# A change to a kernel

A Trainium2 kernel in raw Bass. Each change is traced through the code before it is run; then its result is given, and at the end why.

## The inputs

From the reference program:

~~~python
D_MODEL = 1024
BATCH = 1
SEQ = 1024
DEPTH = 1
GRID_W = 64
CTX_LEN = 256
N_MIXERS = 3
MIX_SHORTCONV = 0
MIX_HYENA = 1
MIX_ATTN = 2
CONV_W = 3
EPS = 1e-6
HY_ORDER = 2
HY_EMB = 33
HY_BANDS = (HY_EMB - 1) // 2
HY_FILTER_HIDDEN = 64
HY_FAST_DECAY = 0.3
HY_SLOW_DECAY = 1.5
HY_TARGET = 1e-2
HEAD_DIM = 128
N_Q_HEADS = D_MODEL // HEAD_DIM
N_KV_HEADS = 2
Q_PER_KV = N_Q_HEADS // N_KV_HEADS
AXIS_DIM = HEAD_DIM // 2
ROPE_THETA = 10000.0
Q_BLOCK = 128
N_EXPERTS = 16
EC_CAPACITY_FACTOR = 2
D_EXPERT = D_MODEL
CHUNK = 64
D_MLSTM = D_MODEL // 2
D_POOL = D_MODEL - D_MLSTM
N_HEADS = 4
HEAD_DIM_2 = D_MLSTM // N_HEADS
CONV_WIDTH = 4
POOL_WINDOWS = (2, 4, 8, 16)
N_POOL_GROUPS = len(POOL_WINDOWS)
POOL_GROUP_DIM = D_POOL // N_POOL_GROUPS
N_EXPERT_GROUPS = 4
EXPERTS_PER_GROUP = 8
N_EXPERTS_2 = N_EXPERT_GROUPS * EXPERTS_PER_GROUP
TOP_K = 2
D_EXPERT_2 = D_MODEL // 2
MOE_BLOCK = 128
COL_U = 0
COL_V = COL_U + D_MLSTM
COL_O = COL_V + D_MLSTM
def setup_inputs(seed=0):
    out = dict(first_inputs(seed))
    for name, value in second_inputs(seed + 1).items():
        if name != "x":
            out[name + "_2"] = value
    return out
def setup_inputs(seed=0):
    import zlib
    import numpy as np
    out = dict(_drawn_inputs(seed))
    spreads = {}
    factors = {'conv_b_2': 2.721,
     'b_igate_2': 64.0,
     'mlstm_norm_g_2': 4.834,
     'b_pool_2': 2.708,
     'b_router_group_2': 12.265,
     'b_router_expert_2': 4.507,
     'final_g_2': 7.713}
    for name, (base, spread) in spreads.items():
        noise = np.random.default_rng([zlib.crc32(name.encode()), seed]).standard_normal(out[name].shape)
        drawn = base * np.exp(spread * noise) if base else spread * noise
        out[name] = jnp.asarray(drawn.astype(out[name].dtype))
    for name, factor in factors.items():
        out[name] = (out[name] * factor).astype(out[name].dtype)
    return out
~~~

## The kernel

This version passes the check below. Parts that the changes do not touch are left out, as marked.

~~~python
from contextlib import ExitStack
import concourse.bass as bass
from concourse import mybir
from concourse.alu_op_type import AluOpType as ALU
F32 = mybir.dt.float32
F32R = mybir.dt.float32r
U32 = mybir.dt.uint32
ACT = mybir.ActivationFunctionType
AX = mybir.AxisListType.X
P = 128
D = 1024
T = 1024
# ... lines 13 to 21 left out
E2 = 32
F2 = 512
NR2 = 4 + E2
SEMS = """
    h2_done x1_done var2 rstd2 h2_out y_ready zs_hi tr2 h2T_ready sq2 zs_lo
    rt_done wait_passed ada_done split_done z_done m1_lo hy_done pool_out m2_y final_done consts
# ... lines 28 to 63 left out
def build(nc, ctx, io, out, room):
# ... lines 65 to 84 left out
    ident = sb("ident", [P, P])
# ... lines 86 to 98 left out
    ps = ctx.enter_context(nc.psum_tensor("ps", [P, 8, 512], F32))
# ... lines 100 to 143 left out
    hidH = sb("hidH", [P, KD, P], F32R, moe)
    hidL = sb("hidL", [P, KD, P], F32R, moe)
# ... lines 146 to 202 left out
    ys = [xz[:, 2 + u, :] for u in range(2)]
    sg = xz[:, 4, :]
    hid = xz[:, 5, :]
# ... lines 206 to 208 left out
    S = {}
    for name in SEMS.split():
        S[name] = ctx.enter_context(nc.semaphore(name))
    lines = [
# ... lines 213 to 233 left out
        [("m1_xT_lo", 2 * E1), ("m2_xT_lo", 2 * (E2 + 1 + NOVF))],
        [("m1_silu", 2 * E1), ("m2_silu", E2), ("ov_silu", NOVF)],
        [("m1_hid", 2 * E1), ("m2_hid", E2), ("ov_hid", 2 * NOVF)],
        [("m1_hT", 2 * E1), ("m2_hT", E2), ("ov_hT", 2 * NOVF)],
        [("m1_hT_hi", 2 * E1), ("m2_hT_hi", E2), ("ov_h", 2 * NOVF)],
        [("m1_hT_lo", 2 * E1), ("m2_hT_lo", E2), ("ov_l", 2 * NOVF)],
        [("m2_y", E2 - 1), ("ov_y", NOVF)],
# ... lines 241 to 257 left out
    past = {}
# ... lines 259 to 287 left out
    SPLITS1, ADAS1 = 3 * KD + KD, 2 * KD + 4 * KD + 6 * KD
    used1 = [-(-(SPLITS1 - s) // SPLIT_RING) for s in range(SPLIT_RING)]
    used1 += [-(-(ADAS1 - s) // ADA_RING) for s in range(ADA_RING)] + [0] * (RING - SPLIT_RING - ADA_RING)
    def split_landed(eng, q, m):
        eng.wait_ge(ring_in[m % SPLIT_RING], 16 * (q + m // SPLIT_RING + 1))
    def ada_landed(eng, q, a):
        eng.wait_ge(ring_in[SPLIT_RING + a % ADA_RING], 16 * (q + a // ADA_RING + 1))
    def m1_landed(eng, e, c):
        eng.wait_ge(ring_in[c % RING], 16 * (used1[c % RING] + 2 * e + c // RING + 1))
    def settle(eng):
        eng.sem_inc(S["wait_passed"])
    def static(q):
        return isinstance(q, int)
    def entry_bank(g):
        return 4 + g % 4 if g < 12 else 6 + g % 2
    def m1_waits(q, r, m):
        return not (static(q) and 2 * q + r == 0 and m < WSETS)
    w_in1 = io["sc_w_in"].rearrange("(k p) n -> p k n", p=P)
    w_out1 = io["sc_w_out"].rearrange("(k p) n -> p k n", p=P)
    ada1 = io["ada_w"].rearrange("(k p) n -> p k n", p=P)
    ada2 = io["ada_w_2"].rearrange("(k p) n -> p k n", p=P)
    moe_g, moe_u, moe_d = (io[n].rearrange("e (k p) n -> e p k n", p=P)
                           for n in ("moe_w_gate", "moe_w_up", "moe_w_down"))
    x_tiles = io["x"].rearrange("(t p) d -> p t d", p=P)
    x1_tiles = x1_dram.rearrange("(t p) d -> p t d", p=P)
    h2_tiles = h2_dram.rearrange("(t p) d -> p t d", p=P)
    w_in2, w_out2 = (io[n].rearrange("(k p) n -> p k n", p=P) for n in ("w_in_2", "w_out_2"))
    m2_g, m2_u = (io[n].rearrange("e (p k) n -> e p (k n)", p=P) for n in ("w_expert_gate_2", "w_expert_up_2"))
    m2_d = io["w_expert_down_2"].rearrange("e (k p) n -> e p k n", p=P)
    x3_tiles = x3_dram.rearrange("(t p) d -> p t d", p=P)
    h4_tiles = h4_dram.rearrange("(t p) d -> p t d", p=P)
    FIRST_O, FIRST_P = 2 * F2, 3 * F2 + 8
    WINDOWS = (2, 4, 8, 16)
    D2_RING = 4
    def d2_at(m):
        return (m % D2_RING, m // D2_RING) if m < 20 else (m - 16, 0)
    d2_uses = [sum(d2_at(m)[0] == s for m in range(24)) for s in range(RING)]
    used2 = [u + 2 * E1 + d2_uses[s] for s, u in enumerate(used1)]
    def m2_at(q, r, c):
        if static(q):
            s = 2 * q + r
            n = c if s == 0 else 12 * s - 4 + c - (8 if s == E2 else 0)
# ... lines 330 to 335 stand in the diff
        with eng.Fori(1, E2 // 2 - 1) as q:
            for r in range(2):
                body(q, r)
        for s in range(E2 - 2, E2 + 1):
            body(s // 2, s % 2)
    def overflow_blocks(eng, overflow):
        eng.wait_ge(S["ov_known"], 1 + past["ov_known"])
        blocks = eng.value_load(oexp_u[0:1, NOVF:NOVF + 1], min_val=0, max_val=NOVF)
        with eng.If(blocks > 0):
            with eng.Fori(0, NOVF) as b:
                with eng.If(blocks > b):
                    overflow(b)
        return blocks
    one_rows = [ring[:, 2 * t, :] for t in range(6)] + [xz[:, 6, :], sg]
    two_rows = [ring[:, 2 * t + 1, :] for t in range(6)] + [xz[:, 7, :], hid]
    x_rows = [(mH, mL)[t // WSETS][:, t % WSETS, :].bitcast(F32) for t in range(NT)]
    row_at = [{}, {}]
    at = [0, 0]
    for b, name, n in ((0, "c", 8), (0, "c_2", 8), (0, "ada_b", 48), (0, "norm_g", 16), (0, "norm1_g_2", 8),
                       (0, "norm2_g_2", 8), (0, "sc_conv", 24), (1, "ada_b_2", 48), (1, "conv_w_2", 16),
                       (1, "conv_b_2", 4), (1, "mlstm_norm_g_2", 4), (1, "mlstm_skip_2", 4), (1, "b_pool_2", 4),
                       (1, "pool_scale_2", 4), (1, "final_g_2", 8)):
        row_at[b][name] = (at[b], n)
        at[b] += n
    def col(name, j, n=1):
        b = 0 if name in row_at[0] else 1
        return cols[:, b, bass.ds(row_at[b][name][0] + j, n)]
    @block.sync
    def _(sp):
        def ada_chunk(src, q, a, k, j, first=False):
            if not first:
                sp.wait_ge(S["ada_done"], 4 * q + a - ADA_RING + 1)
                if not static(q):
                    settle(sp)
            sp.dma_start(ring[:, SPLIT_RING + a % ADA_RING, :],
                         src[:, k, bass.ds(D * j, D)]).then_inc(ring_in[SPLIT_RING + a % ADA_RING], 16)
        def split_chunk(src, q, m, n, first=False):
            if not first:
                sp.wait_ge(S["split_done"], 6 * q + m - SPLIT_RING + 1)
                if not static(q):
                    settle(sp)
            slot = ring[:, m % SPLIT_RING, :]
            sp.dma_start(slot.rearrange("p (k n) -> p k n", n=n) if n < D else slot,
                         src).then_inc(ring_in[m % SPLIT_RING], 16)
        def in_chunks(q, r):
            for p, part in enumerate((1, 2, 0)):
                split_chunk(w_in1[:, :, bass.ds((2 * q + r) * P + part * D, P)], q, 3 * r + p, P,
                            first=static(q) and q == 0)
        for a in range(ADA_RING):
            ada_chunk(ada1, 0, a, a % KD, a // KD, first=True)
        for a in range(ADA_RING, 12):
            ada_chunk(ada1, 0, a, a % KD, a // KD)
        split_chunk(w_in1[:, :, D:D + P], 0, 0, P, first=True)
        for a in range(12, 16):
            ada_chunk(ada1, 0, a, a % KD, a // KD)
        for p, part in ((1, 2), (2, 0)):
            split_chunk(w_in1[:, :, part * D:part * D + P], 0, p, P, first=True)
# ... lines 393 to 447 left out
        for m in range(4, 16):
            first = (0, FIRST_P, FIRST_O)[(m - 4) // 4] + (m % 4) * P
            d2_chunk(m, w_in2[:, :, first:first + P], P)
# ... lines 451 to 495 left out
    def _(pool):
        pool.memset(ones[:], 1.0).then_inc(S["consts"], 1)
        pool.memset(ident[:], 0.0).then_inc(S["consts"], 1)
        pool.memset(neghalf[:], -0.5).then_inc(S["consts"], 1)
        pool.wait_ge(S["consts"], 3)
        pool.affine_select(out=ident[:], in_=ident[:], compare_op=ALU.not_equal, fill=1.0, base=0,
# ... lines 502 to 573 left out
        def add_rows(q, r):
# ... lines 575 to 579 left out
            pool.indirect_dma_start(out=x1_dram, in_=ys[r], in_offset=None, compute_op=ALU.add,
# ... lines 581 to 619 left out
        def pool_sums(g):
            own, dst = tA[:], xz[:, 4 + g, :]
            pool.wait_ge(S["d2_out"], 5 + g)
            src, span = own, 1
# ... lines 624 to 629 left out
        def pool_difference(g, src):
            own, dst = tA[:], xz[:, 4 + g, :]
            step(pool.tensor_tensor(edge[:], src[:, 0:16], invc[:, g, :], ALU.mult))
            step(pool.tensor_scalar(dst, src, 1.0 / WINDOWS[g], None, ALU.mult))
            step(pool.tensor_tensor(dst, dst, own, ALU.subtract))
            pool.tensor_tensor(dst[:, 0:16], edge[:], own[:, 0:16], ALU.subtract).then_inc(S["branch"], 1)
# ... lines 636 to 678 left out
        def weigh_rows(r, col):
            pool.tensor_copy(tok_out[r][:], row_of[:, col]).then_inc(S["m2_row"], 1)
            pool.tensor_tensor(ys[r], ys[r], gate_ffn_row[:], ALU.mult).then_inc(S["m2_row"], 1)
        def scatter_rows(r, row):
            return pool.indirect_dma_start(out=x3_dram, in_=ys[r], in_offset=None, compute_op=ALU.add,
                                           out_offset=bass.IndirectOffsetOnAxis(ap=row[:, 0:1], axis=0),
                                           bounds_check=T - 1, oob_is_err=False)
        def add_y(q, r):
            e = 2 * q + r
            pool.wait_ge(S["m2_y"], e + 1)
# ... lines 689 to 733 left out
    def _(act):
        act.wait_ge(S["rows_zero"], 1)
        def row_load(b, name):
            first, n = row_at[b][name]
            act.dma_start(rows[first:first + n, b, :], io[name]).then_inc(
# ... lines 739 to 763 left out
        def normed_row1(t):
            act.wait_ge(S["rstd_ready"], t // 4 + 1)
            act.activation(xz[:, t, :], xz[:, t, :], ACT.Copy, scale=stat[:, 2, t:t + 1]).then_inc(S["xn_done"], 1)
        def split_hi(q, m, dst, freed=None):
# ... lines 768 to 770 left out
            act.activation(dst, ring[:, m % SPLIT_RING, :], ACT.Copy).then_inc(S["split_hi"], 1)
# ... lines 772 to 775 left out
        def token_hi(g):
            half, c = g // KD, g % KD
            bank = (1, 3, 5, 6)[g % 4]
            act.wait_ge(S["tr_ready"], g + 1)
            if g % 2:
                if g >= 3:
                    act.wait_ge(S["tr_lo"], g - 1)
                act.activation(vtmp[:, 1, :], ps[:, bank, :], ACT.Identity, bias=mod[:, 0, c:c + 1],
                               scale=gain[:, 0, c:c + 1]).then_inc(S["mid_tr"], 1)
            act.activation(hH[:, c, half * 512:half * 512 + 512], ps[:, bank, :], ACT.Identity,
# ... lines 786 to 804 left out
        def f_step(q, r):
# ... lines 806 to 809 left out
            act.activation(gate_c[:].rearrange("p (a b) -> p a b", a=2), ps[:, 0:2, :],
                           ACT.Copy).then_inc(S["c_copied"], 1)
# ... lines 812 to 816 left out
        def row_copy(b):
            act.wait_ge(S["row_tr" + b], 1 + past["row_tr" + b])
            act.activation(rowsT[:], ps[0:32, 6, 0:P], ACT.Copy).then_inc(S["row_copied" + b], 1)
        row_copy("")
        act.wait_ge(S["z_done"], KD)
        def output_stage(b):
            def token_slice(q, r):
# ... lines 824 to 826 left out
                act.activation(zsH[:, r, :, :], xz[:, :, bass.ds(t * P, P)], ACT.Copy).then_inc(S["zs_hi" + b], 1)
# ... lines 828 to 833 left out
            def o_step(q, r):
# ... lines 835 to 837 left out
                if not (static(q) and s == 0):
                    act.wait_ge(S["tr2" + b], s + past["tr2" + b])
                    act.activation(h2T[:].rearrange("p (a b) c -> p a (b c)", a=2), ps[:, 4:6, :],
                                   ACT.Copy).then_inc(S["h2T_ready" + b], 1)
# ... lines 842 to 852 left out
        def m1_split(e, m, waits):
# ... lines 854 to 856 left out
            act.activation(mH[:, m % WSETS, :], ring[:, m % RING, :], ACT.Copy).then_inc(S["m1_hi"], 1)
        def x_hi(e, r, j):
            act.wait_ge(S["m1_xT"], 2 * e + j + 1)
            act.activation(xsH[:, r, 4 * j:4 * j + 4, :].rearrange("p a b -> p (a b)"), ps[:, 6 + j, :],
                           ACT.Copy).then_inc(S["m1_xT_hi"], 1)
# ... lines 862 to 865 left out
        def m1_step(q, r):
            e = 2 * q + r
            for m in range(24):
# ... lines 869 to 872 left out
                if m == 19 or m == 23:
                    j = m // 23
                    act.wait_ge(S["m1_hT"], 2 * e + j + 1)
                    act.activation(hidH[:, 4 * j:4 * j + 4, :].rearrange("p a b -> p (a b)"), ps[:, 2 * j, :],
                                   ACT.Copy).then_inc(S["m1_hT_hi"], 1)
# ... lines 878 to 882 left out
        def d2_hi(m):
# ... lines 884 to 888 left out
            act.activation(dst, ring[:, s, :], ACT.Copy).then_inc(S["d2_hi"], 1)
# ... lines 890 to 894 left out
        for g in range(2):
            act.activation(w_ifH[:, :, 32 * g:32 * g + 4], w_if[:, :, 4 * g:4 * g + 4], ACT.Copy).then_inc(S["if_hi"], 1)
# ... lines 897 to 917 left out
        for i, t in enumerate((4, 6, 0, 2)):
            act.wait_ge(S["v_mm"], 2 * i + 1)
            act.activation(vt[:, t, :, 0:P], ps[:, t, :].rearrange("p (h d) -> p h d", h=4),
                           ACT.Copy).then_inc(S["v_even"], 1)
# ... lines 922 to 941 left out
        def intra_sums(h):
            if h:
                act.wait_ge(S["hn_tr"], h)
            for group, chunks in enumerate(((0, 3), (3, 6), (6, 8))):
                act.wait_ge(S["pv"], 3 * h + group + 1)
                lo, hi = chunks
                act.activation(num[:, lo:hi, :], ps[:, 4 + 2 * (group % 2), 0:(P + 1) * (hi - lo)].rearrange(
                    "p (a b) -> p a b", a=hi - lo), ACT.Copy).then_inc(S["intra_out"], 1)
# ... lines 950 to 952 left out
        def head_inputs(h):
            act.wait_ge(S["q_mm"], h + 1)
            act.activation(qT[h % 2].rearrange("p (a b) -> p a b", a=2), ps[:, 4:6, :], ACT.Copy,
                           scale=P ** -0.5).then_inc(S["q_out"], 1)
            act.wait_ge(S["k_mm"], h + 1)
            act.activation(kT.rearrange("p (a b) -> p a b", a=2), ps[:, 6:8, :], ACT.Copy).then_inc(S["k_out"], 1)
            act.wait_ge(S["kt_mm"], h + 1)
            act.wait_ge(S["small_exp"], h + 1)
            for j in range(NT):
                ins = act.activation(kw[:, P * j:P * j + P], ps[:, 4 + j // 4, (j % 4) * P:(j % 4 + 1) * P], ACT.Copy,
                                     scale=sm[:, h % 2, 0, j:j + 1])
            ins.then_inc(S["kw_out"], 1)
        for i in range(12):
            m, pair, n = 4 + i, ps[:, 2 * (i % 2):2 * (i % 2) + 2, :], i + 1
            act.wait_ge(S["d2_part"], m + 1 + past["d2_part"])
            if i < 8:
                if i:
                    act.wait_ge(S["branch"], i)
                act.activation(tA[:].rearrange("p (a b) -> p a b", a=2), pair, ACT.Copy).then_inc(S["d2_out"], 1)
            else:
                act.wait_ge(S["branch"], 8)
                if i >= 10:
                    act.wait_ge(S["hy_done"], i - 9)
                og = (tA, tB)[i % 2]
                act.activation(og[:].rearrange("p (a b) -> p a b", a=2), pair, ACT.Sigmoid).then_inc(S["d2_out"], 1)
            if 6 + i < 16:
                d2_hi(6 + i)
            if i == 0:
                gates()
            if i < 4:
                act.wait_ge(S["branch"], i + 1)
                act.activation(xz[:, i, :], xz[:, i, :], ACT.Silu, bias=col("conv_b_2", i)).then_inc(S["uc_ready"], 1)
            if i == 2:
                floor()
            if 0 <= n - 5 < 4:
                intra_sums(n - 5)
                squares(n - 5)
            if 0 <= n - 3 < 4:
                weights_exp(n - 3)
            if 0 <= n - 3 < 4:
                head_inputs(n - 3)
        act.wait_ge(S["hy_done"], 4)
        act.wait_ge(S["pool_out"], 4)
        output_stage("_2")
        act.wait_ge(S["route2_a"], 1 + past["route2_a"])
        act.activation(cand[:, :, 0:4], cand[:, :, 0:4], ACT.Exp).then_inc(S["route2_exp"], 1)
        act.wait_ge(S["route2_b"], 1 + past["route2_b"])
        act.activation(r2[:, 5, :], r2[:, 5, :], ACT.Exp).then_inc(S["route2_exp"], 1)
        act.dma_start(final_row[:], io["final_g_2"].rearrange("a b -> (a b)").partition_broadcast(P)
                      ).then_inc(S["final_in"], 16)
        def m2_hi(q, r, c):
            n, slot, wset, turn = m2_at(q, r, c)
            act.wait_ge(ring_in[slot], 16 * (used2[slot] + turn + 1))
            if not (static(q) and n < WSETS):
                act.wait_ge(S["m2_used"], n - WSETS + 1 + past["m2_used"])
            act.activation(mH[:, wset, :], ring[:, slot, :], ACT.Copy).then_inc(S["m2_hi"], 1)
        def x_hi2(e, r, j):
            act.wait_ge(S["m2_xT"], 2 * e + j + 1 + past["m2_xT"])
            act.activation(xsH[:, r, 4 * j:4 * j + 4, :].rearrange("p a b -> p (a b)"), ps[:, 7 - j, :],
                           ACT.Copy).then_inc(S["m2_xT_hi"], 1)
        def y_copy(q, r):
# ... lines 1014 to 1020 stand in the diff
        act.wait_ge(S["rows_known"], 1)
        def m2_step(q, r):
            s = 2 * q + r
            for c in range(12):
                if static(q) and s == 0 and c >= 8:
                    break
                if c == 1 and not (static(q) and s == 0):
# ... lines 1028 to 1038 stand in the diff
                if not (static(q) and s == E2 and c < 8):
                    m2_hi(q, r, c)
            if static(q) and s == 0:
                for j in range(2):
                    x_hi2(1, 1, j)
        m2_steps(act, m2_step)
        def overflow(b):
            used, hi = past["m2_used"] + 12 * E2, past["m2_xT_hi"] + 2 * E2
            for c in range(12):
                if c == 6:
                    act.wait_ge(S["m2_used"], 12 * b + used)
                    act.wait_ge(m2_out[0], 16 * b + 16 * (E2 // 2) + XS_PAST)
                    settle(act)
                    act.activation(ys[0].rearrange("p (a b) -> p a b", a=2), ps[:, 4:6, :], ACT.Copy,
                                   scale=slot_w[:, bass.ds(b + (E2 - 1), 1)]).then_inc(S["ov_y"], 1)
                if c == 9:
                    act.wait_ge(S["m2_used"], 12 * b + 4 + used)
                    act.activation(sg[:, 0:512], ps[:, 0, :], ACT.Silu).then_inc(S["ov_silu"], 1)
                act.wait_ge(ring_in[c], 16 * b + 16 * (used2[c] + E2 + 1))
                act.wait_ge(S["m2_used"], 12 * b + c - WSETS + 1 + used)
                act.activation(mH[:, c % WSETS, :], ring[:, c, :], ACT.Copy).then_inc(S["m2_hi"], 1)
            for j in range(2):
                act.wait_ge(S["ov_hT"], 2 * b + j + 1 + past["ov_hT"])
                act.activation(hidH[:, 2 * j:2 * j + 2, :].rearrange("p a b -> p (a b)"), ps[:, 6 + j, 0:256],
                               ACT.Copy).then_inc(S["ov_h"], 1)
            for j in range(2):
                act.wait_ge(S["m2_xT"], 2 * b + 2 * E2 + 2 + j + 1 + past["m2_xT"])
                act.activation(xsH[:, 0, 4 * j:4 * j + 4, :].rearrange("p a b -> p (a b)"), ps[:, 2 + j, :],
                               ACT.Copy).then_inc(S["m2_xT_hi"], 1)
        overflow_blocks(act, overflow)
        for t in range(NT):
            act.wait_ge(x_in[t], 48)
            act.activation(two_rows[t], x_rows[t], ACT.Square,
                           accum_out=stat[:, 8, t:t + 1]).then_inc(S["sq_final"], 1)
    @block.vector
    def _(dve):
        steps = Steps(dve, S["dve_steps"])
        dve.memset(rows[:], 0.0).then_inc(S["rows_zero"], 1)
        steps.mark(dve.memset(cv[:], 0.0))
        def ada_sum(q, a, k, first, silu_col, acc=acc):
            ada_landed(dve, q, a)
            slot = ring[:, SPLIT_RING + a % ADA_RING, :]
            if first:
# ... lines 1082 to 1091 left out
        def variances1(half):
            own = slice(4 * half, 4 * half + 4)
            dve.wait_ge(S["sq_done"], 4 * half + 4)
            dve.tensor_scalar(stat[:, 1, own], stat[:, 0, own], 1.0 / D, EPS, ALU.mult, ALU.add).then_inc(S["var_ready"], 1)
# ... lines 1096 to 1105 left out
        for half in range(2):
            at = slice(512 * half, 512 * half + 512)
# ... lines 1108 to 1121 left out
        def token_lo(g):
# ... lines 1123 to 1132 left out
            at_g = (slice(None), c, slice(half * 512, half * 512 + 512))
# ... lines 1134 to 1240 left out
        for half in range(2):
            own = slice(4 * half, 4 * half + 4)
            dve.tensor_tensor(aff2[:, :, half, :], aff[:, own, :],
                              smax[:, 2, own].unsqueeze(2).to_broadcast([P, NT // 2, E1]), ALU.mult
# ... lines 1245 to 1247 left out
        for i in range(CAP1 // 8):
            best = slice(8 * i, 8 * i + 8)
# ... lines 1250 to 1286 left out
        def y_out(q, r):
# ... lines 1288 to 1291 left out
            dve.scalar_tensor_tensor(out=ys[r].rearrange("p (a b) -> p a b", a=2), in0=ps[:, 4:6, :],
# ... lines 1293 to 1295 left out
        def m1_step(q, r):
            e = 2 * q + r
            for m in range(24):
# ... lines 1299 to 1304 left out
                if m == 13 or m == 21:
                    n = m // 21
                    dve.wait_ge(S["m1_silu"], 2 * e + n + 1)
                    dve.tensor_tensor(hid[:, 512 * n:512 * n + 512], sg[:, 512 * n:512 * n + 512], ps[:, 2 + n, :],
                                      ALU.mult).then_inc(S["m1_hid"], 1)
                if m == 19 or m == 23:
                    j = m // 23
                    dve.wait_ge(S["m1_hT_hi"], 2 * e + j + 1)
                    part = hidH[:, 4 * j:4 * j + 4, :].rearrange("p a b -> p (a b)")
                    dve.tensor_tensor(hidL[:, 4 * j:4 * j + 4, :].rearrange("p a b -> p (a b)"), ps[:, 2 * j, :],
# ... lines 1315 to 1325 left out
        def variances(half):
            own = slice(4 * half, 4 * half + 4)
            dve.wait_ge(S["sq_done_2"], 4 * half + 4 + past["sq_done_2"])
            dve.tensor_scalar(stat[:, 1, own], stat[:, 0, own], 1.0 / D, EPS, ALU.mult, ALU.add).then_inc(S["var_ready_2"], 1)
# ... lines 1330 to 1339 left out
        for g in range(2):
            dve.wait_ge(S["if_hi"], g + 1)
            at_g = (slice(None), slice(None), slice(32 * g, 32 * g + 4))
# ... lines 1343 to 1347 left out
        for g in range(16):
# ... lines 1349 to 1359 left out
            at_g = (slice(None), c, slice(half * 512, half * 512 + 512))
# ... lines 1361 to 1466 left out
        def pool_back(g):
            bank = 4 + 2 * (g % 2)
            dve.wait_ge(S["pool_mm"], g + 1)
            dve.tensor_scalar(xz[:, 4 + g, :].rearrange("p (a b) -> p a b", a=2), ps[:, bank:bank + 2, :],
# ... lines 1471 to 1588 left out
            dve.tensor_tensor(in_slot[:, NT * i:NT * i + NT, :], iota_s[:].unsqueeze(1).to_broadcast([P, NT, P]),
                              by_expert(place[:, 0, i, :], P), ALU.is_equal).then_inc(S["onehots"], 1)
        step(dve.tensor_tensor(oblk[:], cnt[:, 2, :].unsqueeze(1).to_broadcast([P, NOVF, E2]),
                               iota_b[:].unsqueeze(2).to_broadcast([P, NOVF, E2]), ALU.is_le))
        step(dve.tensor_reduce(oexp[:], oblk[:], AX, ALU.add))
        step(dve.tensor_scalar(oexp[:], oexp[:], float(E2 - 1), None, ALU.min))
        step(dve.tensor_copy(oexp_u[:, 0:NOVF], oexp[:]))
        dve.tensor_copy(oexp_u[:, NOVF:NOVF + 1], cnt[:, 2, E2 - 1:E2]).then_inc(S["ov_known"], 1)
        dve.wait_ge(S["tok_tr"], 1 + past["tok_tr"])
        steps.mark(dve.memset(tokc[:, NBLK:NBLK + 1], 0))
        table = ps[:, 2, 0:3 * (NBLK + 1)].rearrange("p (c b) -> p c b", c=3)[:, :, 0:NBLK]
        step(dve.tensor_copy(tokc[:, 0:NBLK], table[:, 0, :]))
        def tokens2(e, r):
            dve.tensor_copy(tok_in[r][:], tokc[:, bass.ds(e, 1)]).then_inc(S["m2_tok"], 1)
        def m2_lo(q, r, c):
            n, slot, wset, _ = m2_at(q, r, c)
            dve.wait_ge(S["m2_hi"], n + 1 + past["m2_hi"])
            dve.tensor_tensor(mL[:, wset, :], ring[:, slot, :], mH[:, wset, :].bitcast(F32),
                              ALU.subtract).then_inc(S["m2_lo"], 1)
        def x_lo2(e, r, j):
            dve.wait_ge(S["m2_xT_hi"], 2 * e + j + 1 + past["m2_xT_hi"])
            part = xsH[:, r, 4 * j:4 * j + 4, :].rearrange("p a b -> p (a b)")
            dve.tensor_tensor(xsL[:, r, 4 * j:4 * j + 4, :].rearrange("p a b -> p (a b)"), ps[:, 7 - j, :],
                              part.bitcast(F32), ALU.subtract).then_inc(S["m2_xT_lo"], 1)
        def hidden(e, r):
            dve.wait_ge(S["m2_silu"], e + 1 + past["m2_silu"])
            half = slice(512 * r, 512 * r + 512)
            dve.tensor_tensor(hid[:, half], sg[:, half], ps[:, 2 * r + 1, :], ALU.mult).then_inc(S["m2_hid"], 1)
        tokens2(0, 0)
        tokens2(1, 1)
        dve.tensor_copy(slot_w[:], table[:, 1, :]).then_inc(S["rows_known"], 1)
        step(dve.tensor_scalar(slot_t[:, 0, :], table[:, 2, :], -1.0, 1.0, ALU.mult, ALU.add))
        step(dve.scalar_tensor_tensor(out=slot_t[:, 1, :], in0=slot_t[:, 0, :], scalar=float(T), in1=table[:, 0, :],
                                      op0=ALU.mult, op1=ALU.add))
        dve.tensor_copy(row_of[:], slot_t[:, 1, :]).then_inc(S["rows_known"], 1)
        for j in range(2):
            x_lo2(0, 0, j)
        def m2_step(q, r):
            s = 2 * q + r
            if not (static(q) and s + 2 > E2):
                dve.wait_ge(S["m2_xT"], 2 * s + 2 + past["m2_xT"])
                tokens2(s + 2, r)
# ... lines 1631 to 1645 stand in the diff
                for j in range(2):
                    x_lo2(1, 1, j)
        m2_steps(dve, m2_step)
        def overflow(b):
            hi = past["m2_hi"] + 12 * E2
            dve.wait_ge(S["m2_xT"], 2 * b + 2 * E2 + 2 + past["m2_xT"])
            dve.tensor_copy(otok[:], tokc[:, bass.ds(b + (E2 + 1), 1)]).then_inc(S["ov_tok"], 1)
            for c in range(12):
                dve.wait_ge(S["m2_hi"], 12 * b + c + 1 + hi)
                dve.tensor_tensor(mL[:, c % WSETS, :], ring[:, c, :], mH[:, c % WSETS, :].bitcast(F32),
                                  ALU.subtract).then_inc(S["m2_lo"], 1)
            dve.wait_ge(S["ov_silu"], b + 1 + past["ov_silu"])
            dve.wait_ge(S["m2_used"], 12 * b + 12 * E2 + 8 + past["m2_used"])
            for j in range(2):
                half = slice(256 * j, 256 * j + 256)
                dve.tensor_tensor(hid[:, half], sg[:, half], ps[:, 1, half], ALU.mult).then_inc(S["ov_hid"], 1)
            for j in range(2):
                dve.wait_ge(S["ov_h"], 2 * b + j + 1 + past["ov_h"])
                part = hidH[:, 2 * j:2 * j + 2, :].rearrange("p a b -> p (a b)")
                dve.tensor_tensor(hidL[:, 2 * j:2 * j + 2, :].rearrange("p a b -> p (a b)"), ps[:, 6 + j, 0:256],
                                  part.bitcast(F32), ALU.subtract).then_inc(S["ov_l"], 1)
            for j in range(2):
                dve.wait_ge(S["m2_xT_hi"], 2 * b + 2 * E2 + 2 + j + 1 + past["m2_xT_hi"])
                part = xsH[:, 0, 4 * j:4 * j + 4, :].rearrange("p a b -> p (a b)")
                dve.tensor_tensor(xsL[:, 0, 4 * j:4 * j + 4, :].rearrange("p a b -> p (a b)"), ps[:, 2 + j, :],
                                  part.bitcast(F32), ALU.subtract).then_inc(S["m2_xT_lo"], 1)
        blocks = overflow_blocks(dve, overflow)
        dve.wait_ge(S["m2_used"], 12 * blocks + 12 * E2 + past["m2_used"])
        settle(dve)
        dve.wait_ge(m2_out[1], 16 * (E2 // 2 - 1) + XS_PAST)
        last_at = bass.ds(blocks + (E2 - 1), 1)
        steps.mark(dve.tensor_copy(last_tok[:], row_of[:, last_at]))
        dve.scalar_tensor_tensor(out=ys[1].rearrange("p (a b) -> p a b", a=2), in0=ps[:, 4:6, :],
                                 scalar=slot_w[:, last_at], in1=gate_ffn_row[:].rearrange("p (a b) -> p a b", a=2),
                                 op0=ALU.mult, op1=ALU.mult).then_inc(S["last_y"], 1)
        def variance(t):
            dve.wait_ge(S["sq_final"], t + 1 + past["sq_final"])
            dve.tensor_scalar(stat[:, 9, t:t + 1], stat[:, 8, t:t + 1], 1.0 / D, EPS, ALU.mult,
                              ALU.add).then_inc(S["var_final"], 1)
        def finish(t):
            dve.wait_ge(S["rstd_final"], t + 1 + past["rstd_final"])
            dve.scalar_tensor_tensor(out=one_rows[t], in0=x_rows[t], scalar=stat[:, 10, t:t + 1], in1=final_row[:],
# ... lines 1688 to 1695 left out
    def _(pe):
        def three(outs, high, low, rhs, start, stop):
            for o, (rh, rl) in zip(outs, rhs):
                pe.matmul(o, high, rh, start=start, stop=False)
                pe.matmul(o, high, rl, start=False, stop=False)
            for o, (rh, _) in zip(outs, rhs):
                last = pe.matmul(o, low, rh, start=False, stop=stop)
            return last
# ... lines 1704 to 1710 left out
        pe.transpose(ps[:, 6, 0:16], rows[0:16, 0, :], ident[0:16, 0:16]).then_inc(S["cols_tr"], 1)
        def token_transposes1(g):
# ... lines 1713 to 1716 left out
            for j in range(4):
                last = pe.transpose(ps[:, (1, 3, 5, 6)[g % 4], j * P:(j + 1) * P], xz[:, 4 * half + j, c * P:(c + 1) * P],
                                    ident[:])
            last.then_inc(S["tr_ready"], 1)
        def first_part(p, h, k):
            return three([ps[:, 2 * p + h, :]], wH[:, p, k * P:(k + 1) * P], wL[:, p, k * P:(k + 1) * P],
# ... lines 1723 to 1728 left out
        for b in range(2):
            pe.transpose(ps[:, 4, b * P:(b + 1) * P], rows[:, b, :], ident[:]).then_inc(S["cols_tr"], 1)
# ... lines 1731 to 1737 left out
        after = {(0, 0): 4, (0, 1): 5, (0, 2): 6, (0, 3): 7, (0, 4): 8, (0, 5): 9, (0, 6): 10, (0, 7): 11,
                 (1, 1): 12, (1, 3): 13, (1, 5): 14, (1, 7): 15}
# ... lines 1740 to 1747 left out
        def f_step(q, r):
            f = 2 * q + r
            for p in range(3):
# ... lines 1751 to 1757 left out
                for k in range(KD):
                    last = three([ps[:, 2 * p + h, :] for h in range(2)],
# ... lines 1760 to 1767 left out
        def row_transpose(b):
            name = ("", "_2")[b]
            pe.wait_ge(S["row_cols" + name], 1 + past["row_cols" + name])
            pe.transpose(ps[0:32, 6, 0:P], mod[:, b, 16:48], ident[:]).then_inc(S["row_tr" + name], 1)
        in_pairs(pe, KD, f_step)
        row_transpose(0)
        def output_stage(b, router, width):
            def o_step(q, r):
                s = 2 * q + r
                first, final = static(q) and s == 0, static(q) and s == NT
                def transposes():
                    pe.wait_ge(S["h2_done" + b], s + past["h2_done" + b])
                    for c in range(KD):
                        last = pe.transpose(ps[:, 4 + c // 4, (c % 4) * P:(c % 4 + 1) * P], h2t[:, c * P:(c + 1) * P],
                                            ident[:])
                    last.then_inc(S["tr2" + b], 1)
                if not final:
# ... lines 1785 to 1787 left out
                    for k in range(KD):
                        if k == 6 and not first:
                            transposes()
                        if first and b == "":
                            pe.wait_ge(S["split_done"], 3 * KD + k + 1)
                        if first and b == "_2":
                            pe.wait_ge(S["d2_split"], 16 + k + 1 + past["d2_split"])
                        last = three([ps[:, 2 * r + n, :] for n in range(2)], zsH[:, r, k, :], zsL[:, r, k, :],
# ... lines 1796 to 1800 left out
                if first:
# ... lines 1802 to 1812 left out
        for t in range(NT // 2):
            last = pe.transpose(ps[0:2 * E1, 0, t * P:(t + 1) * P], aff2[:, t, :, :].rearrange("p h e -> p (h e)"), ident[:])
# ... lines 1815 to 1819 left out
        pe.transpose(ps[:, 2, 0:2 * E1], top_v[:], ident[0:2 * E1, 0:2 * E1])
        pe.transpose(ps[:, 2, 2 * E1:4 * E1], top_f[:], ident[0:2 * E1, 0:2 * E1]).then_inc(S["topT_tr"], 1)
# ... lines 1822 to 1827 left out
        def x_transposes(e, r, lot):
            pe.wait_ge(xs_in[r], lot)
            for j in range(2):
                if not (static(e) and e == 0):
                    pe.wait_ge(S["m1_xT_lo"], 2 * e + j - 1)
                for c in range(4):
                    last = pe.transpose(ps[:, 6 + j, c * P:(c + 1) * P], xs[r][:, (4 * j + c) * P:(4 * j + c + 1) * P],
                                        ident[:])
# ... lines 1836 to 1838 left out
        def h_transposes(e, j):
            pe.wait_ge(S["m1_hid"], 2 * e + j + 1)
            for c in range(4):
                last = pe.transpose(ps[:, 2 * j, c * P:(c + 1) * P], hid[:, (4 * j + c) * P:(4 * j + c + 1) * P],
                                    ident[:])
            last.then_inc(S["m1_hT"], 1)
        def m1_step(q, r):
            e = 2 * q + r
            first = static(q) and e == 0
            pe.wait_ge(S["m1_xT_lo"], 2 * e + 2)
            for m in range(24):
                pe.wait_ge(S["m1_lo"], 24 * e + m + 1)
                if m < 16:
                    n, kp, u = m // 8, (m % 8) // 2, m % 2
                    bank = ps[:, n + 2 * u, :]
                    if m % 8 == 0 and not first:
                        pe.wait_ge(S["m1_hid"], 2 * e + n - 1)
                        pe.wait_ge(S["m1_hT_lo"], 2 * e)
                    for k2 in range(2):
                        k = 2 * kp + k2
                        w = slice(512 * k2, 512 * k2 + 512)
                        last = three([bank], xsH[:, r, k, :], xsL[:, r, k, :],
                                     [(mH[:, m % WSETS, w], mL[:, m % WSETS, w])], k == 0, k == KD - 1)
                else:
                    k = m - 16
                    if k == 0 and not first:
# ... lines 1865 to 1867 left out
                    last = three([ps[:, 4 + n, :] for n in range(2)], hidH[:, k, :], hidL[:, k, :],
# ... lines 1869 to 1879 left out
        def token_transposes(g):
# ... lines 1881 to 1884 left out
            for j in range(4):
                last = pe.transpose(ps[:, entry_bank(g), j * P:(j + 1) * P], xz[:, 4 * half + j, c * P:(c + 1) * P], ident[:])
            last.then_inc(S["tr_ready_2"], 1)
        def value_rows(m, k2, tiles):
            k, w = 2 * m + k2, slice(512 * k2, 512 * k2 + 512)
            pe.wait_ge(S["d2_split"], m + 1 + past["d2_split"])
            for t in tiles:
                last = three([ps[:, t, :]], gH[:, k, t * P:(t + 1) * P], gL[:, k, t * P:(t + 1) * P],
# ... lines 1893 to 1921 left out
        for k in range(KD):
            last = three([ps[0:36, 4 + h, :] for h in range(2)], w_ifH[:, k, :], w_ifL[:, k, :],
# ... lines 1924 to 1926 left out
        def pair_matmul(bank, lhsT, rhs):
            for a in range(2):
                last = pe.matmul(ps[:, bank + a, :], lhsT, rhs[:, 512 * a:512 * a + 512], start=True, stop=True)
            return last
        def gate_columns():
# ... lines 1932 to 1934 left out
            for j, row in enumerate((xz[0:4, 4, :], xz[0:4, 6, :], negM)):
                for t in range(NT):
                    last = pe.transpose(ps[:, 6, 32 * j + 4 * t:32 * j + 4 * t + 4], row[:, t * P:(t + 1) * P],
                                        ident[0:4, 0:4])
# ... lines 1939 to 1977 left out
        def head_values(h, group):
            bank = 4 + 2 * (group % 2)
# ... lines 1980 to 1988 left out
            for j in ((0, 1, 2), (3, 4, 5), (6, 7))[group]:
                at = slice((P + 1) * (j % 3), (P + 1) * (j % 3 + 1))
                last = pe.matmul(ps[:, bank, at], pm[h % 2][:, P * j:P * j + P], vt[:, j, h, :], start=True, stop=True)
                if j:
                    last = pe.matmul(ps[:, bank + 1, at], qT[h % 2][:, P * j:P * j + P], cst[:, j - 1, :],
                                     start=True, stop=True)
            last.then_inc(S["pv"], 1)
        def head_back(h):
            pe.wait_ge(S["hn_ready"], h + 1)
            pe.wait_ge(S["k_out"], min(h + 3, 4))
            for t in range(NT):
                last = pe.transpose(ps[:, 6 + t // 4, (t % 4) * P:(t % 4 + 1) * P], num[:, t, 0:P], ident[:])
# ... lines 2001 to 2028 left out
        for n in range(12):
            m, bank = 4 + n, 2 * (n % 2)
# ... lines 2031 to 2036 left out
            for k in range(KD):
                last = three([ps[:, bank + h, :] for h in range(2)],
                             uH[:, m % 2, k * P:(k + 1) * P], uL[:, m % 2, k * P:(k + 1) * P],
                             [(gH[:, k, 512 * h:512 * h + 512], gL[:, k, 512 * h:512 * h + 512]) for h in range(2)],
                             k == 0, k == KD - 1)
                if k == KD - 1:
                    last.then_inc(S["d2_part"], 1)
                between(n, k)
        pe.wait_ge(S["small_in"], 16 * 8)
        output_stage("_2", router2, NR2)
        pe.wait_ge(S["masks"], 7)
        pe.wait_ge(S["hot_ready"], 1 + past["hot_ready"])
        pe.matmul(ps[:, 0, 0:NT * E2], ones[:], slotm[:, 0].rearrange("p t e -> p (t e)"), start=True, stop=False)
        pe.matmul(ps[:, 0, 0:NT * E2], tri[:], hot32[:, 2].rearrange("p t e -> p (t e)"), start=False, stop=True)
        pe.matmul(ps[:, 1, 0:E2], ones[:], cnt[:, 5, :], start=True, stop=True).then_inc(S["ranks"], 1)
        for j in range(2 * NT):
            if j % NT == 0:
                pe.wait_ge(S["onehots"], j // NT + 1 + past["onehots"])
            last = pe.matmul(ps[:, 2, 0:3 * (NBLK + 1)], in_slot[:, j, :],
                             in_block[:, j, :, :].rearrange("p c b -> p (c b)"), start=j == 0, stop=j == 2 * NT - 1)
        last.then_inc(S["tok_tr"], 1)
        def in_rows(x, k):
            return x.rearrange("t (p k) -> t k p", k=KD)[:, k, :]
        def x_transposes2(e, r, j, lot):
            pe.wait_ge(xs_in[r], lot + XS_PAST)
            for c in range(4):
                last = pe.transpose(ps[:, 7 - j, c * P:(c + 1) * P], in_rows(xs[r], 4 * j + c), ident[:])
            last.then_inc(S["m2_xT"], 1)
        pe.wait_ge(S["m2_tok"], 1 + past["m2_tok"])
        for j in range(2):
            x_transposes2(0, 0, j, 16)
        def m2_step(q, r):
            s = 2 * q + r
            first, final = static(q) and s == 0, static(q) and s == E2
            if not final:
                pe.wait_ge(S["m2_xT_lo"], 2 * s + 2 + past["m2_xT_lo"])
                if not (static(q) and s < 2):
                    pe.wait_ge(S["m2_hid"], s - 1 + past["m2_hid"])
            for c in range(12):
                n, _, wset, _ = m2_at(q, r, c)
                if first and c >= 8:
                    break
                if c < 8 and not final:
                    pe.wait_ge(S["m2_lo"], n + 1 + past["m2_lo"])
                    for k2 in range(2):
                        k, w = 2 * (c // 2) + k2, slice(512 * k2, 512 * k2 + 512)
# ... lines 2083 to 2096 stand in the diff
                if c >= 8:
# ... lines 2098 to 2113 stand in the diff
                for k2 in range(2):
                    k, w = 2 * (c % 4) + k2, slice(512 * k2, 512 * k2 + 512)
                    last = three([ps[:, c // 4, :]], xsH[:, 0, k, :], xsL[:, 0, k, :],
                                 [(mH[:, c % WSETS, w], mL[:, c % WSETS, w])], k == 0, k == KD - 1)
                last.then_inc(S["m2_used"], 1)
            pe.wait_ge(xs_in[0], 16 * b + XS_PAST + 16 * (E2 // 2) + 32)
            for j in range(2):
                for c in range(4):
                    last = pe.transpose(ps[:, 2 + j, c * P:(c + 1) * P], in_rows(xs[0], 4 * j + c), ident[:])
                last.then_inc(S["m2_xT"], 1)
            for j in range(2):
                pe.wait_ge(S["ov_hid"], 2 * b + j + 1 + past["ov_hid"])
                for c in range(2):
                    last = pe.transpose(ps[:, 6 + j, c * P:(c + 1) * P], hid[:, (2 * j + c) * P:(2 * j + c + 1) * P],
                                        ident[:])
                last.then_inc(S["ov_hT"], 1)
            pe.wait_ge(S["ov_y"], b + 1 + past["ov_y"])
            for k in range(4):
                if k % 2 == 0:
                    pe.wait_ge(S["ov_l"], 2 * b + k // 2 + 1 + past["ov_l"])
                pe.wait_ge(S["m2_lo"], 12 * b + 8 + k + 1 + lo)
                wset = (8 + k) % WSETS
                last = three([ps[:, 4 + h, :] for h in range(2)], hidH[:, k, :], hidL[:, k, :],
                             [(mH[:, wset, 512 * h:512 * h + 512], mL[:, wset, 512 * h:512 * h + 512])
                              for h in range(2)], k == 0, k == 3)
                last.then_inc(S["m2_used"], 1)
        overflow_blocks(pe, overflow)
SHAPES = {
    "x": (T, D), "c": (8, P), "c_2": (8, P), "ada_w": (D, 6 * D), "ada_b": (48, P), "norm_g": (16, P),
    "sc_w_in": (D, 3 * D), "sc_conv": (24, P), "sc_w_out": (D, D), "moe_router": (D, E1),
    "moe_w_gate": (E1, D, D), "moe_w_up": (E1, D, D), "moe_w_down": (E1, D, D),
    "ada_w_2": (D, 6 * D), "ada_b_2": (48, P), "norm1_g_2": (8, P), "norm2_g_2": (8, P),
    "w_in_2": (D, 2056), "conv_w_2": (16, P), "conv_b_2": (4, P), "w_q_2": (4, P, P), "w_k_2": (4, P, P),
    "b_igate_2": (4, 1), "b_fgate_2": (4, 1), "mlstm_norm_g_2": (4, P), "mlstm_skip_2": (4, P),
    "w_pool_2": (4, P, P), "b_pool_2": (4, P), "pool_scale_2": (4, P), "w_out_2": (D, D),
    "w_router_group_2": (D, 4), "b_router_group_2": (1, 4), "w_router_expert_2": (D, E2),
    "b_router_expert_2": (1, E2), "w_expert_gate_2": (E2, D, F2), "w_expert_up_2": (E2, D, F2),
    "w_expert_down_2": (E2, F2, D), "final_g_2": (8, P),
}
def kernel(**inputs):
    import numpy as np
    import concourse.bacc as bacc
# ... lines 2156 to 2165 left out
~~~

## The check

Each version is built for the chip and then run in the instruction-level simulator with its race detector on. The run must end, and the outputs must be finite and agree with the reference within bounds. A version can fail by a data race, a semaphore race, a deadlock, NaN or inf, wrong values, a read of memory that it has not written, or a refusal by the build. The simulator fills memory that was never written with NaN and refuses most reads of bytes that still belong to an earlier tile. The race detector takes semaphore waits and drains, with what follows from them, as order. Queue order serves between TensorE's matmuls and transposes, except in the row-tile case below; on another engine it does not order a compute instruction's write after an earlier compute instruction's read, whatever the distance. It also counts as data races, when nothing orders them, two engines on one PSUM bank and 32-partition quadrant, reads included; two matmuls from different row tiles of one tiling mode into one bank and quadrant; and two Pool instructions in which different Q7 cores both read or both write the same 16 partitions, the cores being counted from each operand's start partition. A wait on an engine's compute instruction covers its earlier compute instructions. Most reads of SBUF or PSUM bytes last written under another tensor's name are refused, padding included.

## Change 1, to the kernel above

~~~diff
--- before.py
+++ after.py
@@ -330,6 +330,8 @@
             return n, n % RING, n % WSETS, n // RING
         n = 12 * r - 4 + c
         return 24 * q + n, n % RING, n % WSETS, 2 * q + n // RING
+    def y_bank(q, e):
+        return 0 if static(q) and e == E2 - 2 else 4
     def m2_steps(eng, body):
         for r in range(2):
             body(0, r)
@@ -1014,7 +1016,8 @@
             e = 2 * q + r
             act.wait_ge(S["m2_used"], (12 * e + 20 if not (static(q) and e == E2 - 1) else 12 * E2) + past["m2_used"])
             act.wait_ge(m2_out[r], 16 * q + XS_PAST)
-            act.activation(ys[r].rearrange("p (a b) -> p a b", a=2), ps[:, 4:6, :], ACT.Copy,
+            bank = y_bank(q, e)
+            act.activation(ys[r].rearrange("p (a b) -> p a b", a=2), ps[:, bank:bank + 2, :], ACT.Copy,
                            scale=slot_w[:, bass.ds(e, 1)]).then_inc(S["m2_y"], 1)
         for j in range(2):
             x_hi2(0, 0, j)
@@ -1028,11 +1031,12 @@
                     act.wait_ge(S["m2_used"], (8 if static(q) and s == 1 else 12 * s - 8) + past["m2_used"])
                     act.activation(sg[:, 512 * (1 - r):512 * (1 - r) + 512], ps[:, 2 * (1 - r), :],
                                    ACT.Silu).then_inc(S["m2_silu"], 1)
-                if c == 6 and not (static(q) and s < 2):
+                last = static(q) and s == E2
+                if c == (11 if last else 6) and not (static(q) and s < 2):
                     y_copy(q - 1, r)
-                if c == 8:
+                if c == (10 if last else 8):
                     act.wait_ge(S["m2_hT"], s + past["m2_hT"])
-                    act.activation(hidH[:, 0:4, :].rearrange("p a b -> p (a b)"), ps[:, 6, :],
+                    act.activation(hidH[:, 0:4, :].rearrange("p a b -> p (a b)"), ps[:, 7 if last else 6, :],
                                    ACT.Copy).then_inc(S["m2_hT_hi"], 1)
                 if c in (9, 11) and not (static(q) and s >= E2):
                     x_hi2(s + 1, 1 - r, (c - 9) // 2)
@@ -1631,15 +1635,18 @@
             for c in range(12):
                 if static(q) and s == 0 and c >= 8:
                     break
-                if c == 1 and not (static(q) and s == 0):
+                last = static(q) and s == E2
+                if c == 1 and not (static(q) and s == 0) and not last:
                     hidden(s - 1, 1 - r)
-                if c == 8 and not (static(q) and s == 0):
+                if c == (9 if last else 8) and not (static(q) and s == 0):
                     dve.wait_ge(S["m2_hT_hi"], s + past["m2_hT_hi"])
-                    dve.tensor_tensor(hidL[:, 0:4, :].rearrange("p a b -> p (a b)"), ps[:, 6, :],
+                    dve.tensor_tensor(hidL[:, 0:4, :].rearrange("p a b -> p (a b)"), ps[:, 7 if last else 6, :],
                                       hidH[:, 0:4, :].rearrange("p a b -> p (a b)").bitcast(F32),
                                       ALU.subtract).then_inc(S["m2_hT_lo"], 1)
                 if c in (9, 11) and not (static(q) and s >= E2):
                     x_lo2(s + 1, 1 - r, (c - 9) // 2)
+                if c == 11 and static(q) and s == E2 - 1:
+                    hidden(s, r)
                 if not (static(q) and s == E2 and c < 8):
                     m2_lo(q, r, c)
             if static(q) and s == 0:
@@ -2083,14 +2090,21 @@
                         last = three([ps[:, 2 * r + c % 2, :]], xsH[:, r, k, :], xsL[:, r, k, :],
                                      [(mH[:, wset, w], mL[:, wset, w])], k == 0, k == KD - 1)
                     last.then_inc(S["m2_used"], 1)
-                if c == 1 and not first:
+                if c == 1 and not first and not final:
                     pe.wait_ge(S["m2_hid"], s + past["m2_hid"])
                     for j in range(4):
                         at = 512 * (1 - r) + j * P
                         last = pe.transpose(ps[:, 6, j * P:(j + 1) * P], hid[:, at:at + P], ident[:])
                     last.then_inc(S["m2_hT"], 1)
-                if c in (3, 5) and not (static(q) and s >= E2):
-                    j = (c - 3) // 2
+                if c == 11 and static(q) and s == E2 - 1:
+                    pe.wait_ge(S["m2_hid"], E2 + past["m2_hid"])
+                    pe.wait_ge(S["m2_xT_lo"], 2 * E2 + 1 + past["m2_xT_lo"])
+                    for j in range(4):
+                        last = pe.transpose(ps[:, 7, j * P:(j + 1) * P], hid[:, 512 * r + j * P:512 * r + j * P + P],
+                                            ident[:])
+                    last.then_inc(S["m2_hT"], 1)
+                if c in (3, 6) and not (static(q) and s >= E2):
+                    j = (c - 3) // 3
                     if j == 1 and not first:
                         pe.wait_ge(S["m2_hT_lo"], s + past["m2_hT_lo"])
                     x_transposes2(s + 1, 1 - r, j, 16 * q + (16 if r == 0 else 32))
@@ -2098,16 +2112,17 @@
                     if c == 8:
                         pe.wait_ge(S["m2_hT_lo"], s + past["m2_hT_lo"])
                         if not (static(q) and s < 2):
-                            pe.wait_ge(S["m2_y"], s - 1)
+                            pe.wait_ge(S["m2_y"], s - 2 if final else s - 1)
                     pe.wait_ge(S["m2_lo"], n + 1 + past["m2_lo"])
                     k = c - 8
-                    last = three([ps[:, 4 + h, :] for h in range(2)], hidH[:, k, :], hidL[:, k, :],
+                    last = three([ps[:, y_bank(q, s - 1) + h, :] for h in range(2)], hidH[:, k, :], hidL[:, k, :],
                                  [(mH[:, wset, 512 * h:512 * h + 512], mL[:, wset, 512 * h:512 * h + 512])
                                   for h in range(2)], k == 0, k == 3)
                     last.then_inc(S["m2_used"], 1)
         m2_steps(pe, m2_step)
         def overflow(b):
             lo = past["m2_lo"] + 12 * E2
+            pe.wait_ge(S["m2_y"], E2 - 1)
             pe.wait_ge(S["m2_xT_lo"], 2 * b + 2 * E2 + 2 + past["m2_xT_lo"])
             for c in range(8):
                 pe.wait_ge(S["m2_lo"], 12 * b + c + 1 + lo)
~~~

### Trace

1. Hunks in order.
 - `y_bank(q, e)` gives 0 for a static q with e == 30, else 4.
 - ACT `y_copy` reads banks `bank:bank+2`.
 - ACT `m2_step`: at s == 32, `y_copy` moves from c 6 to c 11 and the hidH copy from c 8 to c 10, reading bank 7.
 - DVE `m2_step`: at s == 32, `hidden` is dropped and `hidL` moves to c 9, reading bank 7. At s == 31, `hidden(31, 1)` is added at c 11.
 - PE `m2_step`: the hid transposes at s == 32 are dropped. At s == 31, c 11, transposes into bank 7 are added. The second x transpose moves from c 5 to c 6. The down matmuls write `y_bank(q, s - 1)`. The `m2_y` wait becomes s-2 at the final step.
 - PE `overflow`: `wait_ge(S["m2_y"], E2 - 1)` is added.

2. Which steps see y_bank = 0? `m2_steps` runs body(0,0), body(0,1), Fori q = 1..14, then s = 30, 31, 32 with q = 15, 15, 16. In PE the down matmuls of expert s-1 use `y_bank(q, s - 1)`, so bank 0 needs s = 31: q = 15 static, e = 30. In ACT, `y_copy(q - 1, r)` at s = 32 has q-1 = 15, r = 0, e = 30, static: bank 0. At s = 31 it is y_copy(14, 1), e = 29: bank 4. At s = 30 it is y_copy(14, 0), e = 28: bank 4. In the Fori, q-1 is not static: 4. Expert 31 goes to bank 4 on PE at s = 32, and `dve.scalar_tensor_tensor` for ys[1] reads `ps[:, 4:6, :]`. These agree.

3. Numbering. For s >= 1, n = 12s - 4 + c; s = 31 gives 368..379. For s = 32, n = 12*32-4+c-8, so c = 8..11 gives 380..383. `m2_used` totals 384 = 12*E2. Down matmuls of e = 30 end with count 380 = 12*30+20, the value y_copy waits for.

4. Banks 0 and 1 at s = 31. Gate and up of expert s write `ps[:, 2 * r + c % 2, :]`: at s = 31, r = 1, banks 2 and 3. Banks 0 and 1 held expert 30's gate and up. Are they free when the e = 30 down matmuls begin at c 8? ACT Silu at s = 31, c 1 reads `ps[:, 2*(1-r)]` = bank 0 and increments `m2_silu`; DVE `hidden(30, 0)` reads bank 1 and increments `m2_hid` to 31. PE at s = 31, c 1 waits `m2_hid` >= s = 31. `hidden` waited on `m2_silu` >= 31. Both reads are behind PE before c 8.

5. Expert 31's activation. The Silu line `c == 1 and not (s == 0)` in ACT is unchanged and still at s = 32, c 1. It waits `m2_used` >= 12*32-8 = 376, the end of c 7 at s = 31 (n = 375). It reads bank 2, writes sg[512:1024], and brings `m2_silu` to 32. ACT runs it after its whole s = 31 step. DVE's new `hidden(31, 1)` waits `m2_silu` >= 32 and sits at c 11 before `m2_lo(15, 1, 11)`. Does ACT reach the Silu without that m2_lo? ACT's s = 31 ends with m2_hi for c 11, n = 379, waiting `m2_used` >= 379 - WSETS + 1. WSETS is in a left-out line; x_rows holds NT rows as `(mH, mL)[t // WSETS]`, so NT = 8 rows need WSETS >= 4. With WSETS = 4 the wait is 376, PE's c 7. No dependence on n = 379's m2_lo.

6. PE at s = 31, c 11 performs the new transposes before waiting `m2_lo` 380. It needs `m2_hid` >= 32 and `m2_xT_lo` >= 65 + past. Silu needs PE to have done c 7 only; hidden needs Silu. Does `m2_xT_lo` reach 65? That counter is incremented twice per `x_lo2` expert: experts 0..31 give 64. Then s+1 = 32 exists: PE `c in (3, 6) and not (s >= E2)` at s = 31 runs x_transposes2(32, 0, j, ...), so transposes for the 33rd block (2*(E2+1) in the table) exist. DVE `c in (9, 11) and not s >= E2` at s = 31 runs x_lo2(32, 0, 0) at c 9: count 65, and j = 1 at c 11: 66. Which bank? j = 0 uses 7 - 0 = 7. Thus 65 means bank 7's last reader on DVE is finished, and its ACT reader precedes via `m2_xT_hi`. DVE's c 9 comes before c 11's hidden, so no cycle there.

7. ACT side of those: `x_hi2(32, 0, 0)` at c 9 and (…, 1) at c 11 in s = 31 wait `m2_xT` 65 and 66, from PE c 3 and c 6, in place before c 8. DVE at c 11 does x_lo2 j = 1 first (needs `m2_xT_hi` 66, given in ACT's c 11 slot), then hidden(31, 1). ACT then m2_hi n = 379 and goes to s = 32.

8. ACT in s = 32 before the Silu: c 0, `m2_hi` skipped as c < 8. c 1: Silu. Good. Does anything in PE up to c 11 need ACT or DVE work after? PE c 10 needs `m2_lo` n = 378 +1: DVE c 10 emits before c 11. Fine. After PE's transposes, `m2_hT` becomes 32; expected at ACT s = 32: `m2_hT` >= 32. Earlier counts: steps 1..31 at c 1 give 31. Correct.

9. sg and hid halves. `hidden(31, 1)` uses half 512:1024, `ps[:, 3, :]`. Silu wrote sg[512:1024]. PE reads `hid[:, 512 * r + ...]`, r = 1: 512:1024. The earlier user of that half was expert 29, whose transposes at s = 30, c 1 read it. DVE's write after PE's read: DVE reached it behind `m2_silu` 32, behind `m2_used` 376, incremented by PE after that. Ordered. Bank 3 complete for c 7 too: count 376.

10. Bank collision: while hidden reads bank 3 and Silu reads bank 2, PE at s = 31, c 8..10 writes banks 0 and 1. No overlap. Then PE's bank 7 transposes occur after `m2_hid`. PE then does c 11 into banks 0, 1.

11. hidH/hidL at s = 32. ACT c 10 writes `hidH` from bank 7; readers of old hidH include PE's e = 30 down matmuls, n = 376..379, the last of which is issued after the `m2_hT` 32 transposes. Question: is the ACT overwrite of hidH at s = 32 ordered after PE's c 11 matmul at s = 31, which reads hidH[:, 3]? The `m2_hT` wait no longer covers that. In the old order the transposes followed n = 379. Now ACT's c 8 and c 9 m2_hi calls come before the copy: m2_hi(16, 0, 8), n = 380, waits `m2_used` >= 380 - WSETS + 1 = 377; c 9, n = 381, waits 378. With c == 10 the copy precedes m2_hi(c 10). So the waits before it reach 378 for WSETS = 4, and need 380 for n = 379. The `y_copy` wait of 380 was at c 6 and is now at c 11, after it. ACT's other waits in s = 32 before c 10 are Silu's 376, the `ring_in` waits and `m2_hT` 32. None covers n = 379, which PE issues after the transposes and which reads hidH[:, 3, :].

12. Could a larger or smaller WSETS close it? Any WSETS >= 4 gives at most 381 - WSETS + 1 <= 378. WSETS < 4 would index x_rows beyond two tensors. Can another engine supply it? DVE c 8 for s = 32 runs m2_lo after `m2_hi`; ACT does not wait on DVE. The ring loads for n = 380, 381 are issued by SP after older conditions in left-out lines; RING is at least 12 (`ring[:, c, :]` to c 11), so slots free long before n = 379.

13. Same concern for n = 378: it is before the transposes on PE (c 10), covered by the `m2_hT` increment. Only n = 379 (k = 3, slice 384:512 of the copy) is exposed. ACT's write covers hidH[:, 0:4], hence k = 3 included. PE's n = 379 additionally waits `m2_lo` 380, from DVE after hidden and after m2_hi n = 379; ACT meanwhile needs only `m2_hT` and two 1024-column casts whose data may be loaded. Nothing orders them.

14. hidL: DVE c 9 waits `m2_hT_hi` 32 and writes hidL. PE n = 379 reads hidL[:, 3]. DVE's prior waits: m2_lo c 8 on `m2_hi` 381, whose ACT waited 377. Also unordered against n = 379.

15. Remaining places. PE at s = 32, c 8 waits `m2_hT_lo` 32 and `m2_y` >= 30, so banks 4, 5 (e = 29) are read. `m2_y` 30 is y_copy(14, 1) at s = 31. `m2_hT_lo` at c 9 precedes n = 381's m2_lo; n = 380 done at c 8: no cycle. ACT c 11: y_copy waits 380, then m2_hi n = 383 waits 380. Fine. Overflow writes banks 0 and 1 after `m2_y` >= 31; consistent. The x transpose move to c 6: `m2_hT_lo` s comes from DVE c 8, whose `m2_hT_hi` is ACT c 8, needing m2_hi of c 7 (n - 3 used, i.e. c 4 done at most); DVE's c 8 follows m2_lo c 7. No cycle, as PE at c 6 has passed c 4 and c 5.

16. Weighing: counts, banks and slot order all close, and no cycle appears. The one open place is the ACT copy into `hidH` (and DVE into `hidL`) at s = 32 against PE's fourth down matmul of expert 30, because the transposes now precede it and the 380 wait moved behind the copy. It is a write after read across engines with no semaphore between, so the race detector should report it whichever way timing falls. The forecast is a data race.

Verdict before the run: it fails with a data race (chance of passing: 9 in 100).

### Result

The version failed with a data race.

~~~text
RaceCondition: Single-core race (core 0)
READ(hidH) without proper synchronization with prior op WRITE(hidH) which is Activation instruction #1368, but this READ is only synchronized with Activation instructions through #1365.
Prior Instruction I-3921 : ACT Activation wait:S[m1_hT]>=64 out=[dt.float32r@hidH_set:[[1024, 128], [1, 512]]] in=[dt.float32@ps_set+3584:[[4096, 128], [1, 512]], 0, 1, 0] func=ActivationFunctionType.Copy  update:S[m1_hT_hi]++1
Current Instruction I-12204 :  PE Matmult wait:S[m1_lo]>=764 out=[dt.float32@ps_set:[[4096, 128], [1, 512]]] in=[dt.float32r@mH_set+1024:[[6144, 128], [1, 512]], dt.float32r@hidH_set+384:[[1024, 128], [1, 128]]] start_tensor_calc=False stop_tensor_calc=False tile_size=(128, 128) tile_position=(0, 0) 
~~~

## Trying a fix

Step 11 found it. `m1_hT`>=64 is `m2_hT` 32 on the shared semaphore, and ps+3584 is bank 7. PE's `m1_lo`>=764 is `m2_lo` 380, hidH+384 is k = 3. ACT's final copy must wait for `m2_used` 380; that orders DVE's `hidL` write too.

~~~diff
--- before.py
+++ after.py
@@ -1036,4 +1036,6 @@
                     y_copy(q - 1, r)
                 if c == (10 if last else 8):
+                    if last:
+                        act.wait_ge(S["m2_used"], 12 * E2 - 4 + past["m2_used"])
                     act.wait_ge(S["m2_hT"], s + past["m2_hT"])
                     act.activation(hidH[:, 0:4, :].rearrange("p a b -> p (a b)"), ps[:, 7 if last else 6, :],
~~~

Count 380 arrives when PE finishes n = 379, so the copy follows the last read of `hidH`, and `m2_hT_hi` carries that order to `hidL`. The new risk is a cycle, but n = 379 needs only `m2_lo` 380, whose chain runs through the Silu at c 1, before the new wait. Later uncounted increments come from PE in order. What remains is a second fault in the moved banks or in left-out lines. Chance of passing: 88 in 100.

The patched version passed the check.

The pass confirms that the wait for `m2_used` 380 ends the reported race without a deadlock; the patched version was not run on a chip. The patch cures the fault. It gives up the overlap of the `hidH` copy at s == 32 with n = 379; the transposes stay ahead of n = 379. "needs only `m2_lo` 380" is false: PE also waits there for `m2_hid` 32 and `m2_xT_lo` 65, both before it on DVE.

## Why change 1 failed

The Trainium skill's architecture overview gives the rule: engines run in parallel and synchronize only through semaphores. Before the change two things protected these lines. The transposes followed n = 379, so `m2_hT` covered it, and `y_copy` waited for 380 at c 6, ahead of the copy. On a chip, expert 30's last slice could be multiplied with expert 31's values (not run).

The trace in hindsight. The forecast was right. Step 11 decided it and named the reported pair.

WSETS was a guess from a left-out line. The message's row of 6144 and offset 1024 for n = 379 give 6. With 6 in place of 4:
- Step 11's "waits `m2_used` >= 380 - WSETS + 1 = 377" and "waits 378" are 375 and 376.
- Step 5's "With WSETS = 4 the wait is 376, PE's c 7" is in fact 374, PE's c 5; its conclusion stands.
- Step 14's "whose ACT waited 377" is 375.
- Step 15's "m2_hi n = 383 waits 380" is 378, and its "n - 3 used, i.e. c 4 done at most" is n - 5, c 1.

The bound in step 12 holds, but its remark on ring loads rests on left-out lines. The result settles the doubt about `hidH`. Step 14's `hidL` overlap was not reported; by the code it is real, and the patched version orders that write after n = 379.

To carry over. When a signal that also covered the last read of a reused buffer is moved ahead of that read, or a wait that covered it is moved behind the overwrite, check that some remaining wait still orders the overwrite after the read, directly or through another engine, and do so for each buffer (here `hidH` and `hidL`).
